# A change to a kernel

A Trainium2 kernel in Tile. Each change is traced through the code before it is run; then its result is given, and at the end why.

## The inputs

From the reference program:

~~~python
D_MODEL = 1024
BATCH = 1
SEQ = 2048
DEPTH = 1
CONV_CH = D_MODEL
CONV_K = 3
GMLP_CH = D_MODEL
GMLP_GROUPS = 8
GMLP_GROUP_CH = GMLP_CH // GMLP_GROUPS
CHUNK = 128
MEM_LEN = 256
XA_HEADS = 4
XA_HEAD_DIM = D_MODEL // XA_HEADS
XA_WIDTH = XA_HEADS * XA_HEAD_DIM
N_BRANCH = 3
W_IN_SIZES = (CONV_CH, CONV_CH, CONV_CH, GMLP_CH, GMLP_CH, XA_WIDTH, N_BRANCH * D_MODEL)
W_IN_COLS = sum(W_IN_SIZES)
W_IN_SPLITS = tuple(int(s) for s in np.cumsum(W_IN_SIZES)[:-1])
N_EXPERTS = 32
TOP_K = 4
D_FF = D_MODEL
SWIGLU_LIMIT = 7.0
SWIGLU_ALPHA = 1.702
LN_EPS = 1e-5
DEEPNORM_ALPHA = (2 * DEPTH) ** 0.25
DEEPNORM_BETA = (8 * DEPTH) ** -0.25
kernel_name = "hybrid_conv_gmlp_xattn_moe_deepnorm"
_first_inputs = setup_inputs
_narrow_inputs = setup_inputs
~~~

The reference program's inputs, by name, type and shape:

~~~text
x: float32 [1, 2048, 1024]
mem: float32 [1, 256, 1024]
w_in: float32 [1, 1024, 9216]
b_gate: float32 [1, 3072]
conv_w: float32 [1, 3, 1024]
gmlp_ws: float32 [1, 8, 128, 128]
gmlp_b: float32 [1, 8, 128]
gmlp_ln_g: float32 [1, 1024]
gmlp_ln_b: float32 [1, 1024]
mem_ln_g: float32 [1, 1024]
mem_ln_b: float32 [1, 1024]
w_kv: float32 [1, 1024, 2048]
w_conv_proj: float32 [1, 1024, 1024]
w_gmlp_proj: float32 [1, 1024, 1024]
w_xa_proj: float32 [1, 1024, 1024]
w_out: float32 [1, 1024, 1024]
ln1_g: float32 [1, 1024]
ln1_b: float32 [1, 1024]
w_router: float32 [1, 1024, 32]
b_router: float32 [1, 32]
w_gate_up: float32 [1, 32, 1024, 2048]
b_gate_up: float32 [1, 32, 2048]
w_down: float32 [1, 32, 1024, 1024]
b_down: float32 [1, 32, 1024]
ln2_g: float32 [1, 1024]
ln2_b: float32 [1, 1024]
~~~

## The kernel

This version passes the check below. Parts that the changes do not touch are left out, as marked.

~~~python
from contextlib import ExitStack
import concourse.bass as bass
import concourse.tile as tile
from concourse import mybir
from concourse.bass import ds
from concourse.masks import make_identity
from concourse._compat import with_exitstack
F32 = mybir.dt.float32
F32R = mybir.dt.float32r
BF16 = mybir.dt.bfloat16
I32 = mybir.dt.int32
U32 = mybir.dt.uint32
# ... lines 13 to 16 left out
P = 128
D = 1024
KT = D // P
SEQ = 2048
TC = 512
NCHUNK = SEQ // TC
TT = TC // P
NE = 32
# ... lines 25 to 37 left out
LU = SEQ // P + 1
LSH = 12
NBLK = SEQ * TOPK // P + NE
CAPS = (552, 532, 476, 460, 416, 372, 344, 332, 324, 308, 304, 300, 288, 284, 272, 260,
# ... lines 42 to 48 stand in the diff
    def __init__(self, ctx, tc, a, out, dbg=None):
        self.ctx, self.tc, self.nc, self.a, self.out, self.dbg = ctx, tc, tc.nc, a, out, dbg or {}
        self.items = []
        self.bg = []
        self.scat = None
    def split(self, hi, lo, src):
        self.nc.scalar.activation(hi, src, AF.Copy)
        self.nc.vector.tensor_tensor(lo, src, hi.bitcast(F32), ALU.subtract)
    def load_unit(self, src):
        i, self.nraw = self.nraw, (self.nraw + 1) % self.wraws
        wp, tag, bufs = (self.wp, "", 2) if i < 2 else (self.wp2, "2", self.wraws - 2)
# ... lines 60 to 67 left out
        wp, tag, bufs = (self.wp, "", 3) if i < 3 else (self.wp2, "2", self.whalves - 3)
        hi = wp.tile([P, KT // 2, UC], F32R, tag="whi" + tag, name="whi", bufs=bufs)
        lo = wp.tile([P, KT // 2, UC], F32R, tag="wlo" + tag, name="wlo", bufs=bufs)
        return hi, lo
    def split_half(self, raw, q):
        hi, lo = self.half_unit()
        self.split(hi, lo, raw[:, q * 4 : q * 4 + 4, :])
# ... lines 75 to 81 stand in the diff
        wi = [i for i in range(n) if items[i][0] is not None]
        nl = ns = 0
        def load(upto):
            nonlocal nl
            while nl < min(upto, len(wi)):
                raws[wi[nl]] = self.load_unit(items[wi[nl]][0])
                nl += 1
        def split(upto):
            nonlocal ns
            while ns < min(upto, 2 * len(wi)):
                load(ns // 2 + self.wraws)
                i = wi[ns // 2]
                parts.setdefault(i, []).append(items[i][3](raws[i], ns % 2))
# ... lines 95 to 102 stand in the diff
                done += 1
                split(2 * done + self.whalves - 3)
                load(ns // 2 + self.wraws)
                split(2 * done + max(2, self.whalves - 2))
            ps = items[i][1](parts.pop(i, None))
            if self.bg:
                self.bg.pop(0)()
            if items[i][2] is not None:
                items[i][2](ps)
    def mm_ch(self, parts, xh, xl, n, name="mm"):
        ps = self.pp.tile([P, 2, 512], F32, tag="mm", name=name)
        te = self.nc.tensor
        for q in range(2):
            hi, lo = parts[q]
            for ct in range(2):
                cs = slice(ct * P, ct * P + P)
                for k in range(4):
                    kk = q * 4 + k
                    first = q == 0 and k == 0
                    last = q == 1 and k == 3
                    o = ps[:, ct, :n]
                    te.matmul(o, hi[:, k, cs], xh[:, kk, :], start=first, stop=False)
# ... lines 125 to 127 left out
    def mm_tok(self, parts, xh, xl, name="mt"):
        ps = self.pp.tile([P, TT, UC], F32, tag="mm", name=name)
        te = self.nc.tensor
        for q in range(2):
            hi, lo = parts[q]
            for t in range(TT):
                tsl = slice(t * P, t * P + P)
                for k in range(4):
                    kk = q * 4 + k
                    first = q == 0 and k == 0 and t % 2 == 0
                    last = q == 1 and k == 3 and t % 2 == 1
                    o = ps[:, t, :]
                    te.matmul(o, xh[:, kk, tsl], hi[:, k, :], start=first, stop=False)
# ... lines 141 to 143 left out
    def rstd(self, pool, v, n, name, m=P):
        ve = self.nc.vector
# ... lines 146 to 152 left out
        for _ in range(3):
# ... lines 154 to 158 left out
        ve = self.nc.vector
# ... lines 160 to 164 left out
        ve = self.nc.vector
# ... lines 166 to 169 left out
    def constants(self):
        nc, a, cp = self.nc, self.a, self.cp
        self.bgate = cp.tile([P, 3 * KT], F32, name="bgate")
        self.convw = cp.tile([P, 3, KT], F32, name="convw")
        self.gam = cp.tile([P, KT], F32, name="gam")
        self.bet = cp.tile([P, KT], F32, name="bet")
# ... lines 176 to 180 left out
    def phase_a(self):
        nc, tc, a = self.nc, self.tc, self.a
        self.x1d = tc.dram_tile([NROW, D], F32, name="x1d")
        self.yacc = [tc.dram_tile([NROW, D // 2], F32, name=f"yacc{h}") for h in range(2)]
        self.md = tc.dram_tile([D, D], F32, name="md")
        self.vd = tc.dram_tile([D, D], F32, name="vd")
        self.cp = self.ctx.enter_context(tc.tile_pool(name="const", bufs=1))
        self.ident = self.cp.tile([P, P], F32, name="ident")
# ... lines 189 to 191 left out
        self.wraws, self.nraw = 2, 0
        with ExitStack() as c2:
            self.pa = pa = c2.enter_context(tc.tile_pool(name="pa", bufs=1))
# ... lines 195 to 201 left out
            self.gtt = pa.tile([3 * NE, TC], F32R, name="gtt")
# ... lines 203 to 213 left out
            self.run_items()
# ... lines 215 to 218 left out
    def slot(self, tag):
        h = self.pa.tile([P, KT, TC], F32R, tag=tag + "h", name=tag + "h")
        l = self.pa.tile([P, KT, TC], F32R, tag=tag + "l", name=tag + "l")
# ... lines 222 to 224 left out
    def load_x(self, c):
        self.xm = self.pa.tile([P, TT, D], F32, tag="big", name="xm")
        for t in range(TT):
            row = c * TC + t * P
            self.nc.gpsimd.dma_start(self.xm[:, t, :], self.a["x"][0, row : row + P, :])
    def x_transpose(self, k):
        pt = self.tr_psum("xT")
        for t in range(TT):
            self.nc.tensor.transpose(pt[:, t * P : t * P + P], self.xm[:, t, k * P : k * P + P], self.ident)
        self.split(self.xh[:, k, :], self.xl[:, k, :], pt)
    def setup_tasks(self):
        nc, a, pa = self.nc, self.a, self.pa
        te, ve, se, gp = nc.tensor, nc.vector, nc.scalar, nc.gpsimd
        S = {}
        def load_mem():
            S["m"] = pa.tile([P, TT, D], F32, tag="Bh", name="mr")
            gp.dma_start(S["m"][:, 0:2, :], a["mem"][0].rearrange("(t p) d -> p t d", p=P))
            self.bcast_row(S["m"][:, 2, :], a["mem_ln_g"][0])
            self.bcast_row(S["m"][:, 3, :], a["mem_ln_b"][0])
        def mem_ln(t):
            m = S["m"]
# ... lines 246 to 249 left out
        def mem_tr():
            mt = pa.tile([P, 2, KT, MEM], F32R, tag="M", name="memT")
            self.mth, self.mtl = mt[:, 0], mt[:, 1]
            for k in range(0, KT, 2):
                pt = self.tr_psum("mT")
                for j in range(2):
                    for t in range(2):
                        te.transpose(pt[:, j * MEM + t * P : j * MEM + t * P + P], S["m"][:, t, (k + j) * P : (k + j) * P + P], self.ident)
                self.split(self.mth[:, k : k + 2, :], self.mtl[:, k : k + 2, :], pt.rearrange("p (j m) -> p j m", j=2))
# ... lines 259 to 261 left out
        def load_ws():
            S["w"] = pa.tile([P, KT, P], F32, tag="t4", name="wsr", bufs=2)
            gp.dma_start(S["w"], a["gmlp_ws"][0].rearrange("g t s -> t g s"))
            gp.affine_select(S["w"], S["w"], [[0, KT], [-1, P]], ALU.is_ge, 0.0, base=0, channel_multiplier=1)
            wrt = S["wr"] = pa.tile([P, KT, NE], F32, tag="u", name="wrt", bufs=1)
            gp.dma_start(wrt, a["w_router"][0].rearrange("(k p) e -> p k e", p=P))
            self.bcast_row(self.brt, a["b_router"][0])
        def ws_tr():
            self.split(self.wr[:, :, 0, :], self.wr[:, :, 1, :], S["wr"])
            S["f"] = pa.tile([P, KT, P], F32, tag="t4", name="wsf", bufs=2)
            for g in range(0, KT, 4):
                pt = self.tr_psum("wsT")
                for j in range(4):
                    te.transpose(pt[:, j * P : j * P + P], S["w"][:, g + j, :], self.ident)
                se.activation(S["f"][:, g : g + 4, :], pt.rearrange("p (g t) -> p g t", g=4), AF.Copy)
            self.split(self.wst[:, 0], self.wst[:, 1], S["f"])
            S["gb"] = pa.tile([P, KT, P], F32, tag="acc", name="gb")
            gp.dma_start(S["gb"], a["gmlp_b"][0].rearrange("g t -> (g t)").partition_broadcast(P))
        def ws_sum():
            ones = pa.tile([P, P], F32, tag="u", name="ones", bufs=1)
            ve.memset(ones, 1.0)
            for g in range(0, KT, 4):
                pr = self.tr_psum("rs")
                te.matmul(pr, ones, S["f"][:, g : g + 4, :].rearrange("p g t -> p (g t)"), start=True, stop=True)
                for j in range(4):
                    ve.scalar_tensor_tensor(self.b2[:, g + j, :], pr[:, j * P : j * P + P], self.bet[:, g + j : g + j + 1], S["gb"][:, g + j, :], ALU.mult, ALU.add)
        def load_bias():
            bd = S["bd"] = pa.tile([3 * NE, D], F32, tag="t4", name="bd", bufs=2)
            for i in range(3):
                gp.dma_start(bd[i * NE : i * NE + NE, :], a["b_down"][0])
        def bias():
            bd = S["bd"]
            se.activation(self.bst, bd, AF.Copy)
            mid = slice(NE, 2 * NE)
            bl = pa.tile([3 * NE, D], F32, tag="t4", name="bl", bufs=2)
# ... lines 297 to 299 left out
    def setup_items(self):
        nc, a, pa = self.nc, self.a, self.pa
        te, se = nc.tensor, nc.scalar
        def kv_epi(which, j):
            def epi(ps):
                dh, dl = (self.kth, self.ktl) if which == 0 else (self.vth, self.vtl)
                self.split(dh[:, 2 * j : 2 * j + 2, :], dl[:, 2 * j : 2 * j + 2, :], ps[:, :, :MEM])
            return epi
        for which in range(2):
            for j in range(NU):
                c0 = which * D + j * UC
                self.item(a["w_kv"][0][:, c0 : c0 + UC], lambda w: self.mm_ch(w, self.mth, self.mtl, MEM), kv_epi(which, j))
        wq = {}
        def q_tr(h):
            def pe(raws):
                raw = raws[0]
                t = wq[h] = pa.tile([P, 2, 2, D], F32R, tag=("big", "M")[h % 2], name="wqT")
                for d in range(2):
                    for c4 in range(2):
# ... lines 319 to 322 left out
                        self.split(t[:, 0, d, cs], t[:, 1, d, cs], pt)
# ... lines 324 to 326 left out
        def q_mm(h):
            t = wq.pop(h)
            for c4 in range(2):
                stage = pa.tile([P, 4, HD], F32, tag="t4", name="mstage", bufs=2)
# ... lines 331 to 343 left out
        for h in range(HEADS):
            self.item(a["w_in"][0][:, COL_Q + h * HD : COL_Q + h * HD + HD], q_tr(h), None, split=lambda raw, q: raw)
        def v_pe(j):
            def pe(parts):
                for h2 in range(2):
                    stage = pa.tile([P, 4, UC], F32, tag="t4", name="vstage", bufs=2)
# ... lines 350 to 367 left out
        for j in range(NU):
            self.item(a["w_xa_proj"][0][:, j * UC : j * UC + UC], v_pe(j))
    def routing_init(self):
        nc, tc, cp = self.nc, self.tc, self.cp
        gp, ve = nc.gpsimd, nc.vector
        self.lists = tc.dram_tile([NE * P * LW, 2], I32, name="lists")
        pa = self.pa
        lt = pa.tile([P, NE // 2, LU, 2], I32, tag="t4", name="lt", bufs=2)
        gp.memset(lt, 0.0)
        for t in range(0, LU, MT):
            n = min(MT, LU - t)
            gp.iota(lt[:, :, t : t + n, 0], [[0, NE // 2], [P, n]], base=SEQ, channel_multiplier=1)
        lv = self.lists.rearrange("(e p t) w -> p e (t w)", e=NE, p=P)
        for h in range(2):
            gp.dma_start(lv[:, h * NE // 2 : (h + 1) * NE // 2, : 2 * LU], lt.rearrange("p e t w -> p e (t w)"))
        z = pa.tile([P, D], F32, tag="acc", name="z")
        gp.memset(z, 0.0)
        for r in range(SEQ, NROW, P):
            gp.dma_start(self.x1d[r : r + P, :], z)
            for h in range(2):
                gp.dma_start(self.yacc[h][r : r + P, :], z[:, : D // 2])
        self.iota_e = cp.tile([P, NE], F32, name="iota_e")
        gp.iota(self.iota_e, [[1, NE]], base=0, channel_multiplier=0, allow_small_or_imprecise_dtypes=True)
        self.lower = cp.tile([P, P], BF16, name="lower")
        self.ones_b = cp.tile([P, P], BF16, name="ones_b")
# ... lines 393 to 398 stand in the diff
        nc = self.nc
        te, ve = nc.tensor, nc.vector
        ps = self.tr_psum("lg")
        for k in range(KT):
            wv = self.wr[:, k, :, :].rearrange("p h e -> p (h e)")
            te.matmul(ps[:, : 2 * NE], th[:, k, :], wv, start=k == 0, stop=False)
            te.matmul(ps[:, : 2 * NE], tl[:, k, :], wv, start=False, stop=k == KT - 1)
        sm = self.sm
        if t == 0:
            self.v8 = sm.tile([P, TT, 8], F32, tag="v8", name="v8")
            self.i8 = sm.tile([P, TT, 8], U32, tag="i8", name="i8")
        lg = sm.tile([P, NE], F32, tag="lg", name="lg", bufs=2)
        ve.tensor_tensor(lg, ps[:, :NE], self.brt, ALU.add)
        ve.tensor_tensor(lg, ps[:, NE : 2 * NE], lg, ALU.add)
        ve.max(self.v8[:, t, :], lg)
        ve.max_index(self.i8[:, t, :], self.v8[:, t, :], lg)
    def entry(self, dst, pi, ph):
        ve = self.nc.vector
        ve.tensor_scalar(ph, pi, 7, None, ALU.logical_shift_right)
# ... lines 418 to 424 stand in the diff
        sl = slice(t0, t0 + n)
        S = {}
        def choose():
            gt = S["gt"] = sm.tile([P, n, TOPK], F32, tag="gt", name="gt")
            ve.tensor_tensor(gt, self.v8[:, sl, :TOPK], self.v8[:, sl, 0:1].to_broadcast([P, n, TOPK]), ALU.subtract)
# ... lines 430 to 436 stand in the diff
            selb = S["selb"] = scr[:, 1, w : w + w // 2].bitcast(BF16)
            cumb = S["cumb"] = scr[:, 1, w + w // 2 : 2 * w].bitcast(BF16)
            for t in range(n):
                ve.tensor_tensor(eq[:, t], self.iota_e[:, None, :].to_broadcast([P, TOPK, NE]), idf[:, t, :, None].to_broadcast([P, TOPK, NE]), ALU.is_equal)
# ... lines 441 to 444 left out
                ve.tensor_tensor(self.cum, self.cum, sel[:, t, :], ALU.add)
        def place():
            eq, gt = S["eq"], S["gt"]
            ps = self.tr_psum("pos")
# ... lines 449 to 455 stand in the diff
            pf = sm.tile([P, n, TOPK], F32, tag="pf", name="pf")
            ve.tensor_reduce(pf, pq, AX.X, ALU.add)
            pi = sm.tile([P, n, TOPK], I32, tag="pi", name="pi")
            ph = sm.tile([P, n, TOPK], I32, tag="ph", name="ph")
# ... lines 460 to 468 left out
            gp.iota(ent[:, :, :, 0], [[P, n], [0, TOPK]], base=c * TC + t0 * P, channel_multiplier=1)
            for t in range(n):
                for k in range(TOPK):
                    gp.memset(self.pad, 0.0)
                    i = gp.indirect_dma_start(
                        out=self.lists[:], out_offset=bass.IndirectOffsetOnAxis(ap=dst[:, t, k : k + 1], axis=0),
                        in_=ent[:, t, k, :], in_offset=None)
                    if self.scat is not None:
# ... lines 477 to 482 left out
            gs = S["gs"] = scr[:, 1, :w].rearrange("p (t h e) -> p t h e", t=n, h=3)
            g = scr[:, 1, w : w + n * NE].rearrange("p (t e) -> p t e", t=n)
# ... lines 485 to 488 left out
        def spread():
            gs = S["gs"]
# ... lines 491 to 495 left out
    def yacc_init(self, c, t, r):
        nc = self.nc
        for q in range(2):
            ps = self.tr_psum("gb")
            nc.tensor.matmul(ps, self.gtt[:, t * P : t * P + P], self.bst[:, q * 512 : q * 512 + 512], start=True, stop=True)
            x = r[:, t, q * 512 : q * 512 + 512]
# ... lines 502 to 508 stand in the diff
        cp = self.cp
        cb = sm.tile([P, NE], BF16, tag="cb", name="cb")
        ve.tensor_copy(cb, self.cum)
        ps = self.tr_psum("cnt")
        te.matmul(ps[:, :NE], self.ones_b, cb, start=True, stop=True)
        cnt = cp.tile([P, NE], F32, name="cnt")
        ve.tensor_copy(cnt, ps[:, :NE])
        key = cp.tile([P, NE], F32, name="key")
        ve.tensor_scalar(key, cnt, float(NE), None, ALU.mult)
        ve.tensor_tensor(key, key, self.iota_e, ALU.subtract)
        tmp = cp.tile([NE, NE], F32, name="rtmp")
        col = cp.tile([NE, 4], F32, name="rcol")
        ve.tensor_tensor(tmp, key[:NE, :], self.ident[:NE, :NE], ALU.mult)
        ve.tensor_reduce(col[:, 0:1], tmp, AX.X, ALU.add)
        ve.tensor_tensor(tmp, cnt[:NE, :], self.ident[:NE, :NE], ALU.mult)
        ve.tensor_reduce(col[:, 1:2], tmp, AX.X, ALU.add)
        ve.tensor_scalar(tmp, key[:NE, :], col[:, 0:1], None, ALU.is_gt)
# ... lines 526 to 535 stand in the diff
        ve.tensor_copy(self.eid, pe[0:1, :NE])
        self.rcol, self.onehot = col, onehot
    def moe(self, c3):
        tc = self.tc
        self.sm = c3.enter_context(tc.tile_pool(name="sm2", bufs=1))
# ... lines 541 to 543 left out
        self.wp2 = c3.enter_context(tc.tile_pool(name="wp2", bufs=1))
        self.whalves, self.nhalf = 6, 0
        self.wraws, self.nraw = 3, 0
        self.experts()
# ... lines 548 to 562 stand in the diff
                prev, todo = None, self.bulk()
# ... lines 564 to 570 stand in the diff
        for j in range(NU):
            td = todo.get(len(steps) + j, [])
# ... lines 573 to 579 stand in the diff
        te, ve, se, gp = nc.tensor, nc.vector, nc.scalar, nc.gpsimd
        caps = cp.tile([NE, NE], F32, name="caps")
        for r in range(NE):
            gp.memset(caps[:, r : r + 1], float(CAPS[r]))
        v = cp.tile([NE, 8], F32, name="ov")
        vi = cp.tile([NE, 2], I32, name="ovi")
        vb = cp.tile([NE, 2], BF16, name="ovb")
        cap, over, base, top, off = (v[:, i : i + 1] for i in range(5))
# ... lines 588 to 598 left out
        ve.tensor_copy(base, pb[:NE, 0:1])
        ve.tensor_tensor(top, base, over, ALU.add)
        ve.tensor_scalar(off, base, float(-P), None, ALU.mult)
        ve.tensor_tensor(off, off, cap, ALU.add)
        blk = cp.tile([NE, NBLK], F32, name="blk")
        gp.iota(blk, [[1, NBLK]], base=0, channel_multiplier=0, allow_small_or_imprecise_dtypes=True)
        mk = cp.tile([NE, 3, NBLK], F32, name="mk")
        ve.tensor_scalar(mk[:, 0, :], blk, base, None, ALU.is_ge)
# ... lines 607 to 610 left out
        ve.tensor_scalar(mk[:, 2, :], mk[:, 0, :], self.iota_c, None, ALU.mult)
        ones = cp.tile([NE, P], F32, name="oones")
# ... lines 613 to 615 left out
        self.tabs = cp.tile([P, NBLK], F32, name="tabs")
        self.tabe = cp.tile([P, NBLK], I32, name="tabe")
        ve.tensor_copy(self.tabs, pt[:, NBLK : 2 * NBLK])
        ve.tensor_copy(self.tabe, pt[:, 2 * NBLK : 3 * NBLK])
        tot = cp.tile([1, 2], F32, name="tot")
        toti = cp.tile([1, 1], I32, name="toti")
        ve.tensor_reduce(tot[:, 0:1], pt[0:1, :NBLK], AX.X, ALU.add)
        ve.tensor_copy(toti, tot[:, 0:1])
        self.iota_p = cp.tile([P, 1], F32, name="iota_p")
        gp.iota(self.iota_p, [[0, 1]], base=0, channel_multiplier=1, allow_small_or_imprecise_dtypes=True)
        self.toti = toti
    def overflow(self):
        nc, tc = self.nc, self.tc
        n = nc.values_load(self.toti[0:1, 0:1], min_val=0, max_val=NBLK)
        with tc.For_i(0, n, 1) as i:
            e = Expert(self, None)
            e.fetch_block(i)
            e.gather(0)
            e.prep(0)
            for j in range(NU):
                self.eitem(e, "g", j)
                self.eitem(e, "u", j)
            for j in range(NU):
                self.eitem(e, "d", j)
            self.run_items()
# ... lines 641 to 644 left out
    def eitem(self, e, kind, j, todo=()):
        def run(when):
            for w, f in todo:
                if w == when:
                    f()
        def pe(w):
            run("before")
            if any(w == "after" for w, _ in todo):
                self.bg.append(lambda: run("after"))
            return e.down(w, j) if kind == "d" else e.up(w, kind, j)
        def epi(ps):
            if kind == "g":
                e.gate_epi(ps, j)
            elif kind == "u":
                e.up_epi(ps, j)
            else:
                e.down_epi(ps, j)
            run("last")
        self.item((e, kind, j), pe, epi)
    def ln2(self, ys):
        ve, se, sm = self.nc.vector, self.nc.scalar, self.sm
        n = len(ys)
        mv = sm.tile([P, n, 2], F32, tag=f"mv{n}", name="mv2", bufs=2)
        if any(m < P for _, m, _ in ys):
            ve.memset(mv, 0.0)
        for i, (y, m, _) in enumerate(ys):
            self.ln_stats(sm, y, mv[:m, i, :], "2", m)
        rs = self.rstd(sm, mv[:, :, 1], n, "2")
        for i, (y, m, eng) in enumerate(ys):
# ... lines 674 to 676 left out
    def bulk(self):
        def load(t):
            y = self.y4[t % 4]
            for h in range(2):
                self.nc.sync.dma_start(y[:, h * 512 : h * 512 + 512], self.yacc[h][t * P : t * P + P, :])
        def start():
            u = self.px.tile([P, 3, D], F32, tag="xsb", name="gby")
            v = self.px.tile([P, 3, D], F32, tag="actb", name="yyy")
            self.g2, self.bb2 = u[:, 0, :], u[:, 1, :]
            self.y4 = [u[:, 2, :]] + [v[:, i, :] for i in range(3)]
            self.bcast_row(self.g2, self.a["ln2_g"][0])
            self.bcast_row(self.bb2, self.a["ln2_b"][0])
            for t in range(4):
                load(t)
        def norm(t0):
            for t in (t0 + 2, t0 + 3):
                if t0 and t < SEQ // P:
                    load(t)
# ... lines 695 to 697 left out
        todo = {0: [("last", start)]}
        for i in range(SEQ // P // 2):
            todo[1 + i] = [("last", lambda i=i: norm(2 * i))]
        return todo
    def again(self, e, ys, h):
        for t, y in enumerate(ys):
            m = e.rows(t)
            self.nc.gpsimd.indirect_dma_start(
                out=y[:m, h * 512 : h * 512 + 512], out_offset=None, in_=self.yacc[h][:],
                in_offset=bass.IndirectOffsetOnAxis(ap=e.lst[:m, t, 0:1], axis=0))
    def redo(self, e, ys):
        gp, ve = self.nc.gpsimd, self.nc.vector
        ys = [y[: e.rows(t)] for t, y in enumerate(ys)]
        for t0 in range(0, e.T, 2):
            ts = range(t0, min(t0 + 2, e.T))
            self.ln2([(ys[t], e.rows(t), ve if t == e.T - 1 else gp) for t in ts])
            for t in ts:
                gp.memset(self.pad, 0.0)
                i = gp.indirect_dma_start(
# ... lines 717 to 721 left out
class Chunk:
    def __init__(self, k, c):
        self.k, self.c = k, c
    def wcol(self, base, j):
        return self.k.a["w_in"][0][:, base + j * UC : base + j * UC + UC]
    def zx(self, w):
        return self.k.mm_ch(w, self.k.xh, self.k.xl, TC)
    def zt(self, w):
        return self.k.mm_tok(w, self.k.xh, self.k.xl)
    def emit(self, nxt):
        k, c = self.k, self.c
        a = k.a
        last = nxt is None
        if c == 0:
            early, late = k.setup_tasks()
            k.bg += early
# ... lines 738 to 743 left out
        if c == 0:
            k.item(None, lambda w: k.bg.extend(late))
            k.setup_items()
        for j in range(NU):
            k.item(self.wcol(COL_GV, j), self.zt, self.gv_epi(j))
        self.projections(0, a["w_conv_proj"][0], "y", range(NU))
        for j in range(NU):
            k.item(self.wcol(COL_GU, j), self.gu_pe(j), self.gu_epi(j))
        for h in range(HEADS):
            k.item(k.md[:, h * HD : h * HD + HD], self.zt, self.sc_epi(h))
# ... lines 754 to 757 left out
        if not last:
            self.proj_item(2, k.vd, "pr", NU - 2, lambda: nxt.transposes(range(0, KT // 2)))
            self.proj_item(2, k.vd, "pr", NU - 1, lambda: nxt.transposes(range(KT // 2, KT)))
            nxt.conv_item("cc", 0)
            nxt.conv_item("ch", 0)
# ... lines 763 to 774 left out
    def conv_item(self, w, j):
        base = dict(cc=COL_CC, ch=COL_CH, cb=COL_CB)[w]
# ... lines 777 to 779 left out
            self.cc = self.k.pa.tile([P, 2, TC], F32, tag="t4", name="cc", bufs=2)
            self.k.nc.scalar.activation(self.cc, ps, AF.Copy)
        return epi
    def ch_epi(self, j):
        k, pa, ve, se = self.k, self.k.pa, self.k.nc.vector, self.k.nc.scalar
        def epi(ps):
            self.acc = pa.tile([P, 2, TC], F32, tag="acc", name="acc")
            for ct in range(2):
# ... lines 788 to 792 left out
                acc = self.acc[:, ct, :]
# ... lines 794 to 797 left out
    def cb_epi(self, j):
        k, ve = self.k, self.k.nc.vector
        def epi(ps):
            if j == 0:
                self.y = k.slot("A")
            for ct in range(2):
                kk = 2 * j + ct
                acc = self.acc[:, ct, :]
# ... lines 806 to 808 left out
    def gv_epi(self, j):
        k = self.k
        def epi(ps):
            if j == 0:
                self.gv = k.pa.tile([P, TT, D], F32, tag="big", name="gv")
            k.nc.scalar.activation(self.gv[:, :, j * UC : j * UC + UC], ps, AF.Gelu_apprx_tanh)
            if j == NU - 1:
                k.bg += [lambda t=t: self.gv_ln(t) for t in range(TT)]
        return epi
    def gv_ln(self, t):
        k, ve = self.k, self.k.nc.vector
# ... lines 820 to 826 left out
        k.split(*(p[:, 2 * t : 2 * t + 2, :].rearrange("p a b -> p (a b)") for p in self.v), x)
    def gate_item(self, b, j):
        self.k.item(self.wcol(COL_G + b * D, j), self.zx, self.gate_epi(b, j))
    def proj_item(self, b, w, src, j, extra=None):
        k = self.k
        def pe(wt):
            ps = k.mm_ch(wt, *getattr(self, src), TC)
# ... lines 834 to 836 left out
        k.item(w[:, j * UC : j * UC + UC], pe, self.proj_epi(b, j))
# ... lines 838 to 841 left out
    def gate_epi(self, b, j):
        k = self.k
        def epi(ps):
            g = k.pa.tile([P, 2, TC], F32, tag="t4", name="gate", bufs=2)
# ... lines 846 to 854 left out
    def proj_epi(self, b, j):
        k, ve = self.k, self.k.nc.vector
        def epi(ps):
            if b == 0 and j == 0:
                self.M = k.pa.tile([P, KT, TC], F32, tag="M", name="M")
# ... lines 860 to 862 left out
            for ct in range(2):
# ... lines 864 to 871 left out
                if b == 2:
                    k.split(self.mg[0][:, kk, :], self.mg[1][:, kk, :], m)
            if b == 2 and j == NU - 1:
                self.r = k.pa.tile([P, TT, D], F32, tag="M", name="r")
                k.nc.gpsimd.dma_start(self.r, k.a["x"][0, self.c * TC : self.c * TC + TC].rearrange("(t p) d -> p t d", p=P))
# ... lines 877 to 880 left out
    def gu_pe(self, j):
        k, te = self.k, self.k.nc.tensor
        def pe(w):
            ps = self.zx(w)
            fs = []
            for ct in range(2):
# ... lines 887 to 889 left out
                for n in range(TT):
# ... lines 891 to 898 left out
    def gu_epi(self, j):
        k, ve, se = self.k, self.k.nc.vector, self.k.nc.scalar
        def epi(r):
# ... lines 902 to 904 left out
            gs = k.pa.tile([P, 2, TC], F32, tag="t4", name="gelu", bufs=2)
            se.activation(gs, ps, AF.Gelu_apprx_tanh)
            for ct in range(2):
                kk = 2 * j + ct
                t = k.pa.tile([P, TT, P], F32, tag="u", name="ft", bufs=1)
                ve.scalar_tensor_tensor(
                    t, fs[ct].rearrange("p (n t) -> p n t", n=TT), k.gam[:, kk : kk + 1],
                    k.b2[:, kk : kk + 1, :].to_broadcast([P, TT, P]), ALU.mult, ALU.add)
                y = gs[:, ct, :]
                ve.tensor_tensor(y, t.rearrange("p n t -> p (n t)"), y, ALU.mult)
                k.split(self.gm[0][:, kk, :], self.gm[1][:, kk, :], y)
        return epi
    def sc_epi(self, h):
        k, ve, se = self.k, self.k.nc.vector, self.k.nc.scalar
        def epi(ps):
            if h == 0:
                self.p = k.pa.tile([P, TT, D], F32, tag="big", name="probs")
            nm = k.sm.tile([P, TT], F32, tag="nm", name="nm", bufs=2)
            sm = k.sm.tile([P, TT], F32, tag="es", name="es", bufs=2)
            ve.tensor_reduce(nm, ps, AX.X, ALU.max, negate=True)
            for t in range(TT):
                se.activation(self.p[:, t, h * HD : h * HD + HD], ps[:, t, :], AF.Exp, bias=nm[:, t : t + 1], accum_out=sm[:, t : t + 1])
            ve.reciprocal(sm, sm)
            for t in range(TT):
# ... lines 929 to 932 left out
    def p_tr(self, h):
# ... lines 934 to 936 left out
        for mt in range(2):
            kk = 2 * h + mt
            pt = k.tr_psum("pT")
            for t in range(TT):
                k.nc.tensor.transpose(pt[:, t * P : t * P + P], self.p[:, t, kk * P : kk * P + P], k.ident)
            k.split(self.pr[0][:, kk, :], self.pr[1][:, kk, :], pt)
# ... lines 943 to 948 left out
    def out_epi(self, j):
        k, ve = self.k, self.k.nc.vector
        def epi(ps):
            r = self.r[:, :, j * UC : j * UC + UC]
            ve.scalar_tensor_tensor(r, r, ALPHA, ps, ALU.mult, ALU.add)
            if j == NU - 1:
                def norm(t):
                    if t < TT:
                        self.ln1(t)
                    if t:
                        k.router(t - 1, *self.x1t[t - 1])
                for t in range(TT + 1):
                    k.bg.append(lambda t=t: norm(t))
                    if t < TT:
                        k.bg.append(lambda t=t: self.x1_tr(t))
                k.bg += k.route_tasks(self.c, range(TT))
# ... lines 965 to 967 left out
    def wo_item(self, j):
        k = self.k
        def split(raw, q):
            i = 2 * j + q
            if i == 0:
                self.wos = k.slot("X")
            if i < 4:
                hi, lo = (p[:, 2 * i : 2 * i + 2, :].rearrange("p a (b c) -> p (a b) c", b=2) for p in self.wos)
            elif i < 7:
                hi, lo = k.half_unit()
            else:
                self.x1s = k.slot("B")
                hi, lo = (p[:, : KT // 2, UC:] for p in self.x1s)
            k.split(hi, lo, raw[:, q * 4 : q * 4 + 4, :])
            self.wo[j] = self.wo[j] or []
            self.wo[j].append((hi, lo))
            return hi, lo
        k.item(k.a["w_out"][0][:, j * UC : j * UC + UC], lambda w: None, None, split=split)
    def last_pe(self, t):
        k, te = self.k, self.k.nc.tensor
        def pe(_):
            ps = k.pp.tile([P, NU, UC], F32, tag="mm", name="lo")
            xh, xl = self.mg
# ... lines 991 to 996 stand in the diff
                        first = kg == 0 and j % 2 == 0
                        last = kg == KT - 1 and j % 2 == 1
                        o = ps[:, j, :]
# ... lines 1000 to 1029 stand in the diff
        return epi
    def ln1(self, t):
        k = self.k
        x = self.r[:, t, :]
        mv = k.sm.tile([P, 2], F32, tag="mv", name="mv1", bufs=2)
        k.ln_stats(k.sm, x, mv, "1")
# ... lines 1036 to 1042 stand in the diff
        if t == 0:
            if not last:
                self.x1s = k.slot("B")
            self.x1t = {}
        x = self.r[:, t, :]
        i = t % 2 if last else t
        h, l = self.x1t[t] = tuple(p[:, :, i * P : i * P + P] for p in self.x1s)
        for kk in range(0, KT, 4):
            pt = k.tr_psum("x1T")
            for j in range(4):
                k.nc.tensor.transpose(pt[:, j * P : j * P + P], x[:, (kk + j) * P : (kk + j) * P + P], k.ident)
            k.split(h[:, kk : kk + 4, :], l[:, kk : kk + 4, :], pt.rearrange("p (j t) -> p j t", j=4))
class Expert:
    def __init__(self, k, r):
        self.k, self.r = k, r
        self.acc = None
        self.cls = "a" if r is None or r < HALF else "b"
        C = self.C = P if r is None else CAPS[r]
        self.T = -(-C // P)
        self.m = C - (self.T - 1) * P
        self.half = self.m <= P // 2
        self.F = (self.T - 1) * P if self.half else C
        self.mw = self.m if self.T == 1 else max(self.m, 97)
        self.FW = self.F if self.half else (self.T - 1) * P + self.mw
# ... lines 1067 to 1070 left out
    def schedule(self, n):
        todo = {i: [] for i in range(n)}
        todo[0].append(("before", self.fetch))
        for t in range(self.T):
            g = min(1 + 2 * t, n - 4 + t // 2)
            p = min(4 + 2 * t, n - 1)
            todo[g].append(("before", lambda t=t: self.gather(t)))
# ... lines 1078 to 1089 stand in the diff
        nc.sync.dma_start(self.bgu, a["b_gate_up"][0][ds(self.reg, 1), :].rearrange("a (k p) -> p (a k)", p=P), allow_slow_non_contiguous=True)
        nc.gpsimd.tensor_scalar(self.bgu[:, KT:], self.bgu[:, KT:], 1.0, None, ALU.add)
        self.xs = k.px.tile([P, KT, 2, self.C], F32R, tag="xs" + self.cls, name="xs")
        self.xg = {}
    def fetch_block(self, i):
        k, nc = self.k, self.k.nc
        ve = nc.vector
        self.reg = nc.sync.value_load(k.tabe[0:1, ds(i, 1)], min_val=0, max_val=NE - 1)
        self.biases()
# ... lines 1099 to 1112 left out
    def src(self, kind, j):
        a = self.k.a
        if kind == "d":
            w = a["w_down"][0][ds(self.reg, 1), :, j * UC : j * UC + UC]
        else:
            c0 = (kind == "u") * D + j * UC
            w = a["w_gate_up"][0][ds(self.reg, 1), :, c0 : c0 + UC]
# ... lines 1120 to 1122 left out
    def gather(self, t):
        k, nc = self.k, self.k.nc
        m = self.rows(t)
        xg = self.xg[t] = k.px.tile([P, D], F32, tag="xg", name="xg", bufs=2)
        nc.gpsimd.indirect_dma_start(
            out=xg[:m, :], out_offset=None, in_=k.x1d[:],
            in_offset=bass.IndirectOffsetOnAxis(ap=self.lst[:m, t, 0:1], axis=0))
    def prep(self, t):
        k, nc = self.k, self.k.nc
        m = self.rows(t)
        xg = self.xg.pop(t)
        for h in range(0, KT, 4):
            pt = k.tr_psum("xsT").rearrange("p (j t) -> p j t", j=4)
            for j in range(4):
                nc.tensor.transpose(pt[:, j, :m], xg[:m, (h + j) * P : (h + j) * P + P], k.ident[:m, :m])
            cs = slice(t * P, t * P + m)
            k.split(self.xs[:, h : h + 4, 0, cs], self.xs[:, h : h + 4, 1, cs], pt[:, :, :m])
    def up(self, parts, kind, j):
        k, te = self.k, self.k.nc.tensor
        C, xs = self.C, self.xs
        pss = [k.pp.tile([P, 2, 512], F32, tag="mm", name="up") for _ in self.sub]
        for q in range(2):
            hi, lo = parts[q]
            for (s0, s1), ps in zip(self.sub, pss):
                for ct in range(2):
                    cs = slice(ct * P, ct * P + P)
                    for kk in range(4):
                        kg = q * 4 + kk
                        first, last = kg == 0, kg == KT - 1
                        if self.two:
                            o = ps[:, ct, : 2 * C]
                            xv = xs[:, kg, :, :].rearrange("p h c -> p (h c)")
                            te.matmul(o, hi[:, kk, cs], xv, start=first, stop=False)
                            te.matmul(ps[:, ct, :C], lo[:, kk, cs], xs[:, kg, 0, :], start=False, stop=last)
                        else:
                            o = ps[:, ct, : s1 - s0]
                            te.matmul(o, hi[:, kk, cs], xs[:, kg, 0, s0:s1], start=first, stop=False)
# ... lines 1160 to 1162 left out
    def biased(self, t, ps, ct, b, hi_lim, lo_lim, n):
        ve, se = self.k.nc.vector, self.k.nc.scalar
        C = self.C
        if self.two:
            se.activation(t, ps[:, ct, C : 2 * C], AF.Identity, bias=b)
            ve.tensor_tensor(t, ps[:, ct, :C], t, ALU.add)
            if lo_lim is None:
# ... lines 1170 to 1186 left out
    def up_epi(self, pss, j):
        k, ve = self.k, self.k.nc.vector
# ... lines 1189 to 1198 left out
        for (s0, s1), ps, X in zip(self.sub, pss, self.X):
            n = s1 - s0
            for ct in range(2):
# ... lines 1202 to 1210 left out
                if f > s0:
                    k.split(self.act[:, kk, 0, s0:f], self.act[:, kk, 1, s0:f], t[:, : f - s0])
                if s1 > self.F:
                    f = max(f, s0)
                    r0, r1 = f - self.F, s1 - self.F
                    k.split(self.tail[:, kk, 0, r0:r1], self.tail[:, kk, 1, r0:r1], t[:, f - s0 : n])
    def down(self, parts, j):
        k, te = self.k, self.k.nc.tensor
        T = self.T
        pss = [k.pp.tile([P, 4, UC], F32, tag="mm", name="dn") for _ in range(-(-T // 4))]
        for q in range(2):
            hi, lo = parts[q]
            for t in range(T):
                ps = pss[t // 4]
                half = self.half and t == T - 1
                m = self.mw if t == T - 1 else P
                for kk in range(4):
                    kg = q * 4 + kk
                    first = kg == 0 and t % 2 == 0
                    last = kg == KT - 1 and (t % 2 == 1 or t == T - 1)
                    if half:
                        o = ps[:, t % 4, :]
                        av = self.tail[:, kg, :, :].rearrange("p h c -> p (h c)")
                        te.matmul(o, av, hi[:, kk, :], start=first, stop=False)
                        te.matmul(o, av, lo[:, kk, :], start=False, stop=last)
                    else:
                        o = ps[:m, t % 4, :]
                        ah, al = (self.act[:, kg, h, t * P : t * P + m] for h in range(2))
                        te.matmul(o, ah, hi[:, kk, :], start=first, stop=False)
# ... lines 1240 to 1242 left out
    def down_epi(self, pss, j):
        k, nc = self.k, self.k.nc
        ve, se, gp = nc.vector, nc.scalar, nc.gpsimd
        T = self.T
        if j % 2 == 0:
            self.yr = k.px.tile([P, T, D // 2], F32, tag="yr" + self.cls, name="yr")
        cs = slice(j % 2 * UC, j % 2 * UC + UC)
        for t in range(T):
# ... lines 1251 to 1255 left out
            if self.half and t == T - 1:
# ... lines 1257 to 1260 left out
            if self.acc is not None:
                z = self.acc[t][:m, j * UC : j * UC + UC]
                ve.scalar_tensor_tensor(z, src, g, z, ALU.mult, ALU.add)
            se.activation(y, src, AF.Copy, scale=g)
        if j % 2:
            for t in range(T):
                m = self.rows(t)
                gp.memset(k.pad, 0.0)
                i = gp.indirect_dma_start(
                    out=k.yacc[j // 2][:], out_offset=bass.IndirectOffsetOnAxis(ap=self.lst[:m, t, 0:1], axis=0),
                    in_=self.yr[:m, t, :], in_offset=None, compute_op=ALU.add)
                group = f"y{self.r}_{j // 2}"
# ... lines 1273 to 1300 left out
~~~

## The check

Each version is built for the chip and then run in the instruction-level simulator with its race detector on. The run must end, and the outputs must be finite and agree with the reference within bounds. A version can fail by a data race, a semaphore race, a deadlock, NaN or inf, wrong values, a read of memory that it has not written, or a refusal by the build. The simulator fills memory that was never written with NaN and refuses most reads of bytes that still belong to an earlier tile. Tile gives a tile its slot at its first write; tiles of one tag take their slots in the order in which the code first writes them, while other ready work may be reordered; a deadlock over slots is found when the kernel is built.

## Change 1, to the kernel above

~~~diff
--- before.py
+++ after.py
@@ -42,7 +42,8 @@
         216, 212, 208, 196, 188, 188, 184, 176, 176, 160, 112, 104, 96, 80, 64, 52)
 HALF = NE // 2
 LAST = 2
-HEAVY = [r for r in range(HALF) if r != LAST] + [LAST]
+FIRST = HALF - 1
+HEAVY = [FIRST] + [r for r in range(HALF) if r not in (FIRST, LAST)] + [LAST]
 ORDER = tuple(r for i in range(HALF) for r in (NE - 1 - i, HEAVY[i]))
 COL_CB, COL_CC, COL_CH, COL_GU, COL_GV, COL_Q, COL_G = (i * D for i in range(7))
 class Kern:
@@ -75,7 +76,7 @@
         return hi, lo
     def item(self, src, pe, epi=None, split=None):
         self.items.append((src, pe, epi, split or self.split_half))
-    def run_items(self):
+    def run_items(self, first=None):
         items, self.items = self.items, []
         n = len(items)
         raws, parts = {}, {}
@@ -95,8 +96,9 @@
                 if ns % 2:
                     raws.pop(i)
                 ns += 1
-        load(self.wraws)
-        split(2)
+        load(first or self.wraws)
+        if first is None:
+            split(2)
         done = 0
         for i in range(n):
             if items[i][0] is not None:
@@ -393,6 +395,10 @@
         ve.memset(self.ones_b, 1.0)
         gp.affine_select(self.lower, self.ones_b, [[1, P]], ALU.is_gt, 0.0, base=0, channel_multiplier=-1)
         self.pad = cp.tile([P, 1], F32, name="pad")
+        self.rlhs = cp.tile([NE, NE], F32, name="rlhs")
+        ve.memset(self.rlhs, 0.0)
+        gp.iota(self.rlhs[:, 0:1], [[0, 1]], base=0, channel_multiplier=1, allow_small_or_imprecise_dtypes=True)
+        self.iota_c = self.rlhs[:, 0:1]
         self.cum = cp.tile([P, NE], F32, name="cum")
         ve.memset(self.cum, 0.0)
     def router(self, t, th, tl):
@@ -418,7 +424,7 @@
         ve.tensor_scalar(pi, pi, P - 1, 5, ALU.bitwise_and, ALU.logical_shift_left)
         ve.tensor_tensor(pi, pi, ph, ALU.bitwise_or)
         ve.tensor_tensor(dst, dst, pi, ALU.bitwise_or)
-    def route_tasks(self, c, ts):
+    def route_tasks(self, c, ts, tag=("t4", 2)):
         nc, sm = self.nc, self.sm
         te, ve, se, gp = nc.tensor, nc.vector, nc.scalar, nc.gpsimd
         n, t0 = len(ts), ts[0]
@@ -430,7 +436,9 @@
             se.activation(gt, gt, AF.Exp)
             idf = sm.tile([P, n, TOPK], F32, tag="idf", name="idf")
             ve.tensor_copy(idf, self.i8[:, sl, :TOPK])
-            scr = self.pa.tile([P, 2, TC], F32, tag="t4", name="rscr", bufs=2)
+            scr = self.pa.tile([P, 2, TC], F32, tag=tag[0], name="rscr", bufs=tag[1])
+            if n == 1:
+                scr, S["scr"] = (scr[:, i, :].rearrange("p (a b) -> p a b", a=2) for i in range(2))
             eq = S["eq"] = scr[:, 0, : n * P].rearrange("p (t k e) -> p t k e", t=n, k=TOPK)
             w = n * NE
             sel = scr[:, 1, :w].rearrange("p (t e) -> p t e", t=n)
@@ -449,7 +457,7 @@
             po = ps[:, : n * NE]
             te.matmul(po, self.lower, S["selb"], start=True, stop=False)
             te.matmul(po, self.ones_b, S["cumb"], start=False, stop=True)
-            scr = S["scr"] = self.pa.tile([P, 2, TC], F32, tag="t4", name="rscr2", bufs=2)
+            scr = S["scr"] if n == 1 else self.pa.tile([P, 2, TC], F32, tag="t4", name="rscr2", bufs=2)
             pq = scr[:, 0, : n * P].rearrange("p (t k e) -> p t k e", t=n, k=TOPK)
             for t in range(n):
                 ve.tensor_tensor(pq[:, t], po[:, t * NE : t * NE + NE][:, None, :].to_broadcast([P, TOPK, NE]), eq[:, t], ALU.mult)
@@ -502,7 +510,7 @@
             nc.vector.scalar_tensor_tensor(x, x, ALPHA, ps, ALU.mult, ALU.add)
         row = c * TC + t * P
         for h in range(2):
-            nc.gpsimd.dma_start(self.yacc[h][row : row + P, :], r[:, t, h * 512 : h * 512 + 512])
+            nc.sync.dma_start(self.yacc[h][row : row + P, :], r[:, t, h * 512 : h * 512 + 512])
     def rank(self):
         nc, sm = self.nc, self.sm
         te, ve, se, gp = nc.tensor, nc.vector, nc.scalar, nc.gpsimd
@@ -526,10 +534,7 @@
         ve.tensor_reduce(col[:, 2:3], tmp, AX.X, ALU.add)
         onehot = cp.tile([NE, NE], F32, name="onehot")
         ve.tensor_scalar(onehot, self.iota_e[:NE, :], col[:, 2:3], None, ALU.is_equal)
-        lhs = cp.tile([NE, NE], F32, name="rlhs")
-        ve.memset(lhs, 0.0)
-        gp.iota(lhs[:, 0:1], [[0, 1]], base=0, channel_multiplier=1, allow_small_or_imprecise_dtypes=True)
-        self.iota_c = lhs[:, 0:1]
+        lhs = self.rlhs
         pe = self.tr_psum("eid")
         te.matmul(pe[:NE, :NE], lhs, onehot, start=True, stop=True)
         self.eid = cp.tile([1, NE], I32, name="eid")
@@ -548,15 +553,34 @@
         self.overflow()
     def experts(self):
         exps = [Expert(self, r) for r in ORDER]
+        l, h, nxt = exps[:3]
+        l.number()
+        h.number()
+        def start(_):
+            l.list()
+            h.list()
+            l.gather(0)
+            h.gather(0)
+            l.prep(0)
+        def prep(t):
+            h.prep(t)
+            if t + 2 < h.T:
+                h.gather(t + 2)
+        self.item(None, start)
+        steps = [(x, kind, j) for x, kind, j in (
+            (l, "g", 0), (l, "u", 0), (h, "g", 0), (h, "u", 0), (l, "g", 1), (l, "u", 1), (l, "g", 2), (l, "u", 2),
+            (h, "g", 1), (h, "u", 1), (l, "g", 3), (l, "u", 3),
+            (l, "d", 0), (h, "g", 2), (h, "u", 2), (l, "d", 1), (l, "d", 2), (h, "g", 3), (h, "u", 3), (l, "d", 3))]
+        todo = {12 + n: x for n, x in nxt.schedule(8).items()}
+        todo[0] = [("after", lambda: h.gather(1))] + [("after", lambda t=t: prep(t)) for t in range(h.T - 1)]
+        todo[1] = [("after", lambda: prep(h.T - 1))]
+        for n, (x, kind, j) in enumerate(steps):
+            self.eitem(x, kind, j, todo.get(n, ()))
         for i, e in enumerate(exps):
-            prev = exps[i - 1] if i else None
+            if i < 2:
+                continue
+            prev = exps[i - 1]
             nxt = exps[i + 1] if i + 1 < len(exps) else None
-            if i == 0:
-                e.fetch()
-                for t in range(e.T):
-                    e.gather(t)
-                for t in range(e.T):
-                    e.prep(t)
             if nxt is None:
                 for j in range(NU):
                     self.eitem(prev, "d", j)
@@ -564,7 +588,7 @@
             steps = [(x, kind, j) for j in range(NU) for x, kind in ((e, "g"), (e, "u"), (prev, "d")) if x is not None]
             if nxt is not None:
                 todo = nxt.schedule(len(steps))
-            if i == 2:
+            if i == 4:
                 todo[1].append(("after", self.overflow_table))
             for n, (x, kind, j) in enumerate(steps):
                 self.eitem(x, kind, j, todo.get(n, ()))
@@ -573,7 +597,7 @@
             if j == 1:
                 td = td + [("last", lambda: (self.again(e, self.y4[: e.T], 1), self.again(e, self.y4[: e.T], 0), setattr(e, "acc", self.y4)))]
             self.eitem(e, "d", j, td)
-        self.run_items()
+        self.run_items(first=1)
         self.redo(e, self.y4[: e.T])
     def overflow_table(self):
         nc, tc, cp = self.nc, self.tc, self.sm
@@ -991,6 +1015,10 @@
             tsl = slice(t * P, t * P + P)
             for q in range(2):
                 for j in range(NU):
+                    if t >= 2 and (q, j) == (0, 1):
+                        k.router(t - 2, *self.x1t[t - 2])
+                    if t >= 1 and (q, j) == (1, 2):
+                        self.x1_tr(t - 1)
                     hi, lo = self.wo[j][q]
                     for kk in range(4):
                         kg = q * 4 + kk
@@ -1000,30 +1028,29 @@
                         te.matmul(o, xh[:, kg, tsl], hi[:, kk, :], start=first, stop=False)
                         te.matmul(o, xh[:, kg, tsl], lo[:, kk, :], start=False, stop=False)
                         te.matmul(o, xl[:, kg, tsl], hi[:, kk, :], start=False, stop=last)
-                if q == 0:
-                    if t >= 2:
-                        k.router(t - 2, *self.x1t[t - 2])
-                    if t >= 1:
-                        self.x1_tr(t - 1)
             return ps
         return pe
     def last_epi(self, t):
         k, ve = self.k, self.k.nc.vector
         def epi(ps):
+            if t == TT - 1:
+                early = k.route_tasks(self.c, range(TT - 2))
+                for f in early:
+                    f()
             r = self.r[:, t, :]
             ve.scalar_tensor_tensor(r, r, ALPHA, ps.rearrange("p j c -> p (j c)"), ALU.mult, ALU.add)
             self.ln1(t)
             if t == TT - 1:
-                first, second = (k.route_tasks(self.c, range(h, h + 2)) for h in (0, 2))
+                third, fourth = k.route_tasks(self.c, [t - 1], ("acc", 1)), k.route_tasks(self.c, [t])
                 k.router(t - 1, *self.x1t[t - 1])
+                third[0]()
                 self.x1_tr(t)
-                first[0]()
-                first[1]()
+                third[1]()
                 k.router(t, *self.x1t[t])
-                second[0]()
+                fourth[0]()
+                fourth[1]()
                 k.rank()
-                second[1]()
-                for f in (first[2], second[2]):
+                for f in (third[2], fourth[2]):
                     f()
                 for i in range(TT):
                     k.yacc_init(self.c, i, self.r)
@@ -1036,7 +1063,7 @@
         rs = k.rstd(k.sm, mv[:, 1:2], 1, "1")
         k.ln_affine(x, mv[:, 0:1], rs, self.lw[:, 0, :], self.lw[:, 1, :])
         row = self.c * TC + t * P
-        k.nc.gpsimd.dma_start(k.x1d[row : row + P, :], x)
+        k.nc.sync.dma_start(k.x1d[row : row + P, :], x)
     def x1_tr(self, t):
         k = self.k
         last = self.c == NCHUNK - 1
@@ -1078,12 +1105,17 @@
             todo[p].append(("after", lambda t=t: self.prep(t)))
         return todo
     def fetch(self):
-        k, nc, a = self.k, self.k.nc, self.k.a
-        self.reg = nc.sync.value_load(k.eid[0:1, self.r : self.r + 1], min_val=0, max_val=NE - 1)
-        self.biases()
+        self.number()
+        self.list()
+    def number(self):
+        k = self.k
+        self.reg = k.nc.sync.value_load(k.eid[0:1, self.r : self.r + 1], min_val=0, max_val=NE - 1)
+    def list(self):
+        k, nc = self.k, self.k.nc
         self.lst = k.sm.tile([P, SEQ // P, 2], I32, tag="lst", name="lst", bufs=3)
         src = k.lists.rearrange("(e p t) w -> e p (t w)", e=NE, p=P)[ds(self.reg, 1), :, : 2 * (LU - 1)]
         nc.sync.dma_start(self.lst.rearrange("p t w -> p (t w)"), src.rearrange("a p x -> (a p) x"))
+        self.biases()
     def biases(self):
         k, nc, a = self.k, self.k.nc, self.k.a
         self.bgu = k.sm.tile([P, 2 * KT], F32, tag="bgu", name="bgu", bufs=3)
~~~

### Trace

1. The diff in order.
- `HEAVY` starts with rank 15 and ends with rank 2.
- `run_items(first)` may load one unit and skip `split(2)`.
- `rlhs`/`iota_c` move from `rank` to `routing_init`, pool `cp`.
- `route_tasks` takes a tag; for n == 1 one scratch tile serves both roles.
- The `yacc` and `x1d` stores move to the sync queue.
- `experts` hand-orders ranks 31 and 15 (tags `xs`, `xg`, `lst`, `bgu`); `overflow_table` moves to i == 4.
- `last_pe` moves the router and transposes inside the matmul loop.
- `last_epi` splits the routing 2+1+1.
- `fetch` becomes `number` plus `list`.

2. Order of experts. `HEAVY` has 1 + 14 + 1 = 16 entries, each of 0..15 once. `ORDER` is 31, 15, 30, 0, 29, 1, ..., 16, 2. Classes still alternate b, a. The last is rank 2, as `redo` had before. No expert is lost or repeated.

3. `run_items(first=1)`. Item 0 has no source, so `load(1)` fetches unit 0 and `start` runs with None. At item 1, `done` is 1 and the first `split` goes to 2+6-3 = 5 halves. With ns = 0 it calls `load(3)`, so units 0, 1, 2 fill three raws. Unit 3 is loaded at ns = 2, after `raws.pop(i)` of unit 0. The later `split` goes to 2+4 = 6 halves, equal to `whalves`. Item 1 pops halves 0 and 1, which exist. Does an item ever find no parts? At done = d, at least 2d halves are split, so no.

4. Are registers set before the weight addresses need them? Ranks 31 and 15 get `number()` before any item. For rank 30, `nxt.schedule(8)` is shifted by 12, so `fetch` runs before step 12's matmuls. Its first weight unit is index 20. At step n the loads reach index n+5, so index 20 is loaded at step 15. The register is set by then. For i = 2 to 30 there are 12 steps per expert with the fetch at the first, an ample lead.

5. Steps and their data. The list has 8 + 4 + 8 = 20 steps. For rank 31 the pairs g0..g3, u0..u3 end at step 11, and d0..d3 are at 12, 15, 16, 19. For rank 15 the ups end at 18, and its downs come as `prev` at i = 2. Each `g` is directly followed by the `u` of the same expert and j, so the gate result is used before another gate is made. Every down comes after all four ups of its expert.

6. Preparation of rank 15: C = 260, T = 3, last tile of 4 rows. `start` writes `xg` for rank 31 tile 0 and rank 15 tile 0, filling two slots, then `l.prep(0)` frees the first. After step 0's matmuls `bg` runs `gather(1)`, `prep(0)`, `gather(2)`, `prep(1)`. The third write reuses rank 31's slot, the fourth the slot that `prep(0)` freed. After step 1 comes `prep(2)`. Step 2 is the first reader of `h.xs`, so all 260 columns are written. This assumes `bg` is empty on entry; the printed last-chunk code (`last_epi`) runs its tasks directly and adds none to it.

7. Slots of the second round. Rank 30 has T = 1: gather at 13, prep at 16, writing tag `xsb`. The last reader of rank 31's `xsb` is step 11. `lst` has three slots, used by 31, 15, 30. The fourth is rank 0's at step 20, and rank 31's last scatter is traced in the epilogue of step 19. The same holds for `bgu`. Class b activations are rewritten by rank 30's up at step 21, after d3. The tags of `tail` and `X` are in left-out lines. The old order also held a reading `prev` beside a writing `e`, one of each class, and the new one has the same shape, so the printed lines show no new demand.

8. `list()` calls `biases()` last, and `biases` sets `xg = {}` and `xs`; both gathers follow it. `fetch_block` still calls `biases` after setting `reg`. The names hold.

9. `last_pe`. `ps` is [128, 4, 256] fp32, 4 KiB, two banks: j = 0, 1 and j = 2, 3. At (0,1) and (1,2) the groups are open while router or transpose matmuls run. Does their start flag clear bits of these banks? They write `tr_psum` tiles, live at the same time as `ps`, and two live tiles never share a bank. The Trainium skill's PSUM page confines the clearing to the output's own bank. Closed.

10. Reuse of `x1s`, slot t % 2. pe(1) transposes 0, pe(2) does router(0) then transpose 1, pe(3) does router(1) then transpose 2 into slot 0. The epilogue does router(2), then transpose 3 into slot 1, then router(3). Each slot is read before it is rewritten. ln1(t-1) was emitted in the earlier epilogue, so the source rows are written.

11. Routing 2+1+1. `early` needs `v8`/`i8` for tiles 0 and 1; router(1) ran in pe(3). `cum` grows by tiles 0 and 1, then 2, then 3 at `fourth[0]`, and `rank` follows. The positions of tile 2 use `cum` of 0 and 1. Correct order.

12. Scratch for n == 1. The unpacking of the generator evaluates both items before `scr` is rebound, so both see the original tile. Half 0 holds `eq` 0:128 and, in its second part, `sel` 0:32, `selb` 32:48, `cumb` 48:64. Half 1 takes `pq` 0:128, then `gs` 0:96 and `g` 96:128 of its second 256. Nothing overlaps. The third task's tile, tag `acc`, bufs 1, lives to `third[2]`; the last convolution use is long past and the fourth uses `t4`. Thus no cycle. `gt` with one slot is read in `third[1]` before `fourth[0]` rewrites it.

13. For n of 2 or 4, `S["scr"]` is no longer set. Printed `place` uses the local `scr`, and printed `spread` starts from `S["gs"]`. Lines 485 to 488 and 491 to 495 are left out, so whether another reader exists is unseen.

14. Sync stores. `x1d` row tiles are read by the gathers on gpsimd. Two queues give no order by themselves, and neither did one queue, by the DMA page of the Trainium skill; the semaphores that Tile derives on the DRAM tile order them. `yacc_init` overwrites `r` in place after the `x1d` store reads it, a tracked write after read. Both stores are plain fp32 with no cast or accumulate, so the hardware path allows them. The moved stores wait only on work earlier in program order.

15. `rlhs`: memset on vector, iota on column 0, both on one tracked tile, before `rank` reads it. It came from `cp` before too, so there is no growth. `overflow_table` at i == 4 finds `todo[1]` from a 12-step schedule and still precedes `overflow`.

16. Weighing. No printed line yields a fault. The riskiest new access is `h.xs` at step 2, closed by the `todo[0]` and `todo[1]` tasks popped from `bg` in steps 0 and 1. Next is the unset `S["scr"]`, unseen in part, then unseen scatter-dependency lines around the moved stores. The forecast is a pass.

Verdict before the run: it passes the check (chance of passing: 80 in 100).

### Result

The version passed the check.

## Why change 1 passed

A near version deadlocked:

~~~text
DeadlockException: Deadlock detected!
Tile rscr2_19979 (needed by I-19980, InstTensorTensor from kernel.py::461) is waiting for a slot of tag 't4' of pool 'pa' (bufs=2); all of that tag's slots are held by rscr2_19846, rscr_19956.
If the tiles on a line above must be live at the same time, raise bufs= for their tag or give some of them another tag.
  line 1327, in kernel: with tile.TileContext(nc) as tc:
~~~

From that version to this one:

~~~diff
--- before.py
+++ after.py
@@ -425,5 +425,5 @@
         ve.tensor_tensor(pi, pi, ph, ALU.bitwise_or)
         ve.tensor_tensor(dst, dst, pi, ALU.bitwise_or)
-    def route_tasks(self, c, ts):
+    def route_tasks(self, c, ts, tag=("t4", 2)):
         nc, sm = self.nc, self.sm
         te, ve, se, gp = nc.tensor, nc.vector, nc.scalar, nc.gpsimd
@@ -437,5 +437,7 @@
             idf = sm.tile([P, n, TOPK], F32, tag="idf", name="idf")
             ve.tensor_copy(idf, self.i8[:, sl, :TOPK])
-            scr = self.pa.tile([P, 2, TC], F32, tag="t4", name="rscr", bufs=2)
+            scr = self.pa.tile([P, 2, TC], F32, tag=tag[0], name="rscr", bufs=tag[1])
+            if n == 1:
+                scr, S["scr"] = (scr[:, i, :].rearrange("p (a b) -> p a b", a=2) for i in range(2))
             eq = S["eq"] = scr[:, 0, : n * P].rearrange("p (t k e) -> p t k e", t=n, k=TOPK)
             w = n * NE
@@ -456,5 +458,5 @@
             te.matmul(po, self.lower, S["selb"], start=True, stop=False)
             te.matmul(po, self.ones_b, S["cumb"], start=False, stop=True)
-            scr = S["scr"] = self.pa.tile([P, 2, TC], F32, tag="t4", name="rscr2", bufs=2)
+            scr = S["scr"] if n == 1 else self.pa.tile([P, 2, TC], F32, tag="t4", name="rscr2", bufs=2)
             pq = scr[:, 0, : n * P].rearrange("p (t k e) -> p t k e", t=n, k=TOPK)
             for t in range(n):
@@ -1034,11 +1036,11 @@
             if t == TT - 1:
                 early = k.route_tasks(self.c, range(TT - 2))
-                early[0]()
-                early[1]()
+                for f in early:
+                    f()
             r = self.r[:, t, :]
             ve.scalar_tensor_tensor(r, r, ALPHA, ps.rearrange("p j c -> p (j c)"), ALU.mult, ALU.add)
             self.ln1(t)
             if t == TT - 1:
-                third, fourth = (k.route_tasks(self.c, [i]) for i in (t - 1, t))
+                third, fourth = k.route_tasks(self.c, [t - 1], ("acc", 1)), k.route_tasks(self.c, [t])
                 k.router(t - 1, *self.x1t[t - 1])
                 third[0]()
@@ -1049,5 +1051,5 @@
                 fourth[1]()
                 k.rank()
-                for f in (early[2], third[2], fourth[2]):
+                for f in (third[2], fourth[2]):
                     f()
                 for i in range(TT):
~~~

The weak place is tag `t4` of pool `pa`, two slots, in the final epilogue. The message shows the near version stuck on that tag: `rscr2_19979`, by the code the third task's second scratch, waits while `rscr2_19846` and `rscr_19956` hold both slots. By the code these are likely the early task's second scratch, kept for `spread` through `gs`, and the third task's own first scratch, kept because `place` reads `eq`. There `early[2]` was traced only after `k.rank()`, behind the write that needed its slot. The message states the rule: tiles that must live together need more slots or another tag.

Three edits remove the cycle. `for f in early: f()` runs the early `spread` at once, so both early `t4` tiles have had their last readers before the third task starts. `scr = S["scr"] if n == 1 else ...` removes the second tile of a one-tile task; the two halves of one [P, 2, TC] tile serve instead. `("acc", 1)` takes the third task off `t4`, leaving the fourth with one `t4` tile. The halves do not overlap: `eq` and `sel`/`selb`/`cumb` lie in half 0, `pq`, `gs` and `g` in half 1. Which of the three edits alone would suffice was not run.

On a chip. No chip run of this version is shown, and a pass in the simulator leaves that open.

The trace in hindsight. Step 12 decided it: one scratch tile per single task, third on `acc`, fourth on `t4`. But its "Thus no cycle" skipped the early task, which still takes two `t4` tiles; its `spread` is now traced before the third task, so neither is still needed when the fourth takes its one `t4` tile. Step 4 is false at "the loads reach index n+5": at step n the load count is n+5, so the last index is n+4, and index 20 is loaded at step 16, not "at step 15". Its conclusion stands, since the register is set at step 12. Steps 7, 13 and 14 leaned on left-out lines: other tags, readers of `S["scr"]`, and scatter dependencies. The passing run shows no fault in any of them in the simulator.

To carry over. When routing work is split into more tasks sharing a two-slot tag, list for each task which scratch tile its last stage still reads, and check that this stage is traced before the write that needs the slot.
